# A change to a kernel

A Trainium2 kernel in raw Bass. Each change is traced through the code before it is run; then its result is given, and at the end why.

## The inputs

From the reference program:

~~~python
D_MODEL = 1024
BATCH = 1
SEQ = 512
DEPTH = 1
BLOCK = 128
EPS = 1e-6
MLA_HEADS = 8
MLA_NOPE = 64
MLA_ROPE = 32
MLA_V = 64
MLA_KV_RANK = 256
ROPE_THETA = 10000.0
DIL_PATTERNS = ((128, 1), (512, 4), (2048, 16))
N_DIL_GROUPS = 3
DIL_HEADS = 8
DIL_HEAD_DIM = 64
N_EXPERT_GROUPS = 4
EXPERTS_PER_GROUP = 8
N_EXPERTS = N_EXPERT_GROUPS * EXPERTS_PER_GROUP
TOP_K_EXPERT = 2
D_FF_EXPERT = 256
MLA_Q_COLS = MLA_HEADS * (MLA_NOPE + MLA_ROPE)
DIL_COLS = 3 * N_DIL_GROUPS * DIL_HEADS * DIL_HEAD_DIM
GATE_COLS = 2 * D_MODEL
IN_COLS = MLA_Q_COLS + MLA_KV_RANK + MLA_ROPE + DIL_COLS + GATE_COLS
DEPTH_2 = 2
HEAD_DIM = 64
MOBA_HEADS = 8
SB_HEADS = 8
MOBA_WIDTH = MOBA_HEADS * HEAD_DIM
SB_WIDTH = SB_HEADS * HEAD_DIM
ATTN_IN = 3 * (MOBA_WIDTH + SB_WIDTH)
ATTN_OUT = MOBA_WIDTH + SB_WIDTH
MOBA_BLOCK = 256
MOBA_TOPK = 3
MOBA_Q_CHUNK = 32
SB_Q_BLOCK = 128
ROPE_THETA_2 = 500000.0
ROPE_DIMS = HEAD_DIM // 4
GDN_HEADS = 8
GDN_HEAD_DIM = 128
GDN_CONV = 4
def setup_inputs(seed=0):
    out = dict(first_inputs(seed))
    for name, value in second_inputs(seed + 1).items():
        if name != "x":
            out[name + "_2"] = value
    return out
def setup_inputs(seed=0):
    import zlib
    import numpy as np
    out = dict(_drawn_inputs(seed))
    spreads = {}
    factors = {'norm_attn': 4.388,
     'b_gate': 8.0,
     'norm_ckv': 5.895,
     'q_norm_mla': 8.0,
     'k_norm_mla': 8.0,
     'q_norm_dil': 8.0,
     'k_norm_dil': 5.146,
     'b_router_group': 59.16,
     'b_router_expert': 21.522,
     'norm_mix_g_2': 3.19,
     'norm_ffn_g_2': 13.592,
     'gdn_norm_g_2': 26.694,
     'norm_ffn': 5.57}
    for name, (base, spread) in spreads.items():
        noise = np.random.default_rng([zlib.crc32(name.encode()), seed]).standard_normal(out[name].shape)
        drawn = base * np.exp(spread * noise) if base else spread * noise
        out[name] = jnp.asarray(drawn.astype(out[name].dtype))
    for name, factor in factors.items():
        out[name] = (out[name] * factor).astype(out[name].dtype)
    return out
~~~

## The kernel

This version passes the check below. Parts that the changes do not touch are left out, as marked.

~~~python
from contextlib import ExitStack
import numpy as np
import concourse.bass as bass
from concourse import mybir
F32 = mybir.dt.float32
F32R = mybir.dt.float32r
I32 = mybir.dt.int32
U32 = mybir.dt.uint32
ALU = mybir.AluOpType
ACT = mybir.ActivationFunctionType
AX = mybir.AxisListType
P = 128
S = 512
NT = S // P
# ... lines 15 to 17 left out
NEG = -1e30
MLA_H, NOPE, ROPE, MLA_V, KV_RANK = 8, 64, 32, 64, 256
MLA_D = NOPE + ROPE
GROUPS, DIL_H, HD = 3, 8, 64
# ... lines 22 to 24 left out
NE = N_GRP * PER_GRP
FF = 256
CAP = 64
NPAIR = NE // 2 + 8
NOVER = 2 * NPAIR - NE
MOE_WIDTH = 2560 + 8 * D
H = 8
# ... lines 32 to 42 left out
C_GATE = C_DIL + 3 * GROUPS * DIL_H * HD
def constants():
    r = np.arange(P)
    part, col = r[:, None], r[None, :]
    chunk = part // CHUNK == col // CHUNK
    strip = np.zeros((P, 31), np.float32)
    strip[:, 15] = 1
    i, j = r[:, None], np.arange(2 * P)[None, :]
    delta = i + P - j
    far = -NEG
    dist0 = np.where((delta >= 0) & (delta <= P), delta, far)
    dist1 = np.where(col <= part, (part - col) * DIL[1], far)
    same = (part - col) % (DIL[2] // STRIDE) == 0
    dist2 = np.where(same & (col <= part), (part - col) * STRIDE, far)
    levels = [((col >> l) % 2 == 1) & ((part >> l) % 2 == 0) & (col >> (l + 1) == part >> (l + 1))
              for l in range(LEVELS)]
    half, half2 = ROPE // 2, ROPE2 // 2
    f1 = np.float32(10000.0) ** (-np.arange(half, dtype=np.float32) / np.float32(half))
    f2 = np.float32(500000.0) ** (-np.arange(half2, dtype=np.float32) * np.float32(2.0) / np.float32(ROPE2))
    parts = {
        "ident": np.eye(P), "ones": np.ones((P, P)),
        "before": part < col,
        "chunk_upto": chunk & (part <= col),
        "chunk_all": chunk,
# ... lines 67 to 73 stand in the diff
        "freq1": np.tile(f1, (P, 1)), "freq2": np.tile(f2, (P, 1)),
        "expert": np.tile(np.arange(NE), (P, 1)), "group": np.tile(np.arange(8), (P, 1)),
        "block": np.tile(np.arange(NPAIR), (P, 1)),
        "thresholds": np.tile(CAP * np.arange(1, S // CAP), (P, 1)),
        "token": r[:, None] + P * np.arange(NT)[None, :],
        "dist0": dist0, "dist1": dist1, "dist2": dist2,
        "slot": np.tile(np.arange(P), (P, 1)),
    }
    at, n, out = {}, 0, []
    for name, a in parts.items():
        a = np.asarray(a, np.float32)
        at[name] = (n, a.shape[1])
        n += a.shape[1]
        out.append(a)
    return np.ascontiguousarray(np.concatenate(out, 1)), at
def offsets(widths):
    out, at = {}, 0
# ... lines 91 to 98 left out
class Count:
    def __init__(self, k, engine, name):
        self.k, self.engine, self.n, self.base = k, engine, 0, 0
        self.sem = k.semaphore(name)
        k.counts.append(self)
    def one(self):
        self.n += 1
        self.k.recent[self.engine] = (self.sem, self.n)
        return self.sem, 1
    def at(self, i):
        return self.sem, self.base + i
    def last(self):
        return self.sem, self.n
class Chunk:
    def __init__(self, slot, kt, n, src):
        self.slot, self.src, self.kt = slot, src, kt
        self.prev, self.freed = slot.held, []
        self.w = slot.buf[:, 0:kt * n].rearrange("p (k n) -> p k n", k=kt)
        slot.count += 16
        self.ready = (slot.sem, slot.count)
        slot.held = self
class Slot:
    def __init__(self, buf, sem, marks=()):
        self.buf, self.sem, self.count = buf, sem, 0
        self.held = self
        self.freed = list(marks)
class Weights:
    def __init__(self, slots):
        self.slots = slots
# ... lines 128 to 131 left out
class Unit:
    def __init__(self, k, i, chunk):
        self.i, self.chunk, self.kt = i, chunk, chunk.kt
        self.hi, self.lo = k.splits[i % len(k.splits)]
class Block:
    def __init__(self, k, i, chunk, k0, n):
        self.i, self.chunk, self.k0, self.kt, self.n = i, chunk, k0, chunk.kt, n
        self.hi, self.lo = (t[:, 0:chunk.kt * n].rearrange("p (k n) -> p k n", n=n) for t in k.wide[i % 3])
class Kernel:
    def __init__(self, nc, ctx, io, at):
        self.nc, self.ctx, self.io, self.at_ = nc, ctx, io, at
        self.areas, self.stage = [ctx], 0
        self.counts, self.recent = [], {}
        self.squared = Count(self, "ACT", "squared")
        self.rooted = Count(self, "ACT", "rooted")
        self.shifted = Count(self, "ACT", "shifted")
        self.act_copied = Count(self, "ACT", "act_copied")
        self.exped = Count(self, "ACT", "exped")
        self.gained = Count(self, "ACT", "gained")
# ... lines 151 to 159 stand in the diff
        self.h_inv = Count(self, "DVE", "h_inv")
        self.h_hi = Count(self, "ACT", "h_hi")
        self.h_rows = Count(self, "DVE", "h_rows")
        self.h_lo = Count(self, "DVE", "h_lo")
        self.totalled = Count(self, "DVE", "totalled")
        self.folded = Count(self, "POOL", "folded")
        self.pool_lo = Count(self, "POOL", "pool_lo")
        self.pool_units = 0
        self.scaled = Count(self, "DVE", "scaled")
        self.inverted = Count(self, "DVE", "inverted")
        self.reduced = Count(self, "DVE", "reduced")
        self.normed = Count(self, "DVE", "normed")
        self.maxed = Count(self, "DVE", "maxed")
        self.biased = Count(self, "DVE", "biased")
        self.dve_copied = Count(self, "DVE", "dve_copied")
        self.evacuated = Count(self, "DVE", "evacuated")
# ... lines 176 to 181 left out
        self.dve_step = Count(self, "DVE", "dve_step")
        self.block_hi = Count(self, "ACT", "block_hi")
        self.block_lo = Count(self, "DVE", "block_lo")
        self.early_lo = Count(self, "POOL", "early_lo")
        self.used = Count(self, "PE", "used")
        self.summed = Count(self, "PE", "summed")
        self.projected = Count(self, "PE", "projected")
        self.turned = Count(self, "PE", "turned")
        self.scored = Count(self, "PE", "scored")
        self.weighed = Count(self, "PE", "weighed")
        self.finished = Count(self, "PE", "finished")
        self.product = Count(self, "PE", "product")
        self.mod_turned = Count(self, "PE", "mod_turned")
# ... lines 195 to 200 stand in the diff
        self.weight_slots = [Slot(self.sb(f"weights{i}", [P, 2048]), self.semaphore(f"weights{i}_in"))
                             for i in range(4)]
        self.weights = Weights(list(self.weight_slots))
        self.scr = [self.sb(f"scratch{i}", [P, 512]) for i in range(13)]
        self.xT = self.sb("xT", [P, KD, S])
        self.mod = self.sb("mod", [P, 2, 6, KD])
        self.cols = self.sb("cols", [P, sum(n for _, n in COLS.values())])
    def semaphore(self, name):
        return self.ctx.enter_context(self.nc.semaphore(name))
# ... lines 210 to 220 left out
    def next_stage(self):
        self.pool_units = 0
        for c in self.counts:
            c.base = c.n
    def meet(self):
        nc = self.nc
        for engine in (nc.tensor, nc.scalar, nc.vector, nc.gpsimd):
# ... lines 228 to 236 left out
    def const(self, name, rows=P):
        a, n = self.at_[name]
        first = self.at_["dist0"][0]
        if a >= first:
            a -= first
            return self.mixed[:, 0, :][0:rows, a:a + n]
        return self.consts[0:rows, a:a + n]
# ... lines 244 to 247 left out
def padded_tiles(k, row):
    both = (k.mixed[:, row:row + 4, :].rearrange("p a t -> p (a t)"), k.arena[:, 0:4 * S])
    return [both[i // 2][:, i % 2 * H * P:(i % 2 + 1) * H * P].rearrange("p (h t) -> p h t", h=H) for i in range(NT)]
EVEN, ODD = (slice(0, HD), slice(0, H, 2)), (slice(HD, P), slice(1, H, 2))
def heads_of(view, heads):
    return view.rearrange("p (h d) -> p h d", h=heads)
# ... lines 254 to 259 left out
def split_hi_act(k, u):
    act = k.nc.scalar
    act.wait_ge(*u.chunk.ready)
    if u.i >= len(k.splits):
        act.wait_ge(*k.product.at(u.i - len(k.splits) + 1))
    act.copy(u.hi[:, 0:u.kt, :], u.chunk.w).then_inc(*k.hi.one())
# ... lines 266 to 283 left out
def block_hi_act(k, b, free=None):
    act = k.nc.scalar
    act.wait_ge(*b.chunk.ready)
    if free:
        act.wait_ge(*free)
    act.copy(b.hi, b.chunk.w).then_inc(*k.block_hi.one())
# ... lines 290 to 294 left out
    b.ready = k.block_lo.last()
# ... lines 296 to 300 left out
    b.ready = k.early_lo.last()
# ... lines 302 to 308 left out
def block_pe(k, b, i, bank, tokens):
    if i == 0:
        k.nc.tensor.wait_ge(*b.ready)
    for kk in range(b.kt):
        mm = block_rows_pe(k, b, kk, bank, tokens, b.k0 + kk == KD - 1)
# ... lines 314 to 317 left out
def first_blocks_pe(k, blocks, banks, tokens):
    pe = k.nc.tensor
    for b in blocks:
        pe.wait_ge(*b.ready)
# ... lines 322 to 344 left out
        for x, bank in ((u, banks[0]), (v, banks[1])):
# ... lines 346 to 350 left out
        for x, bank in ((u, banks[0]), (v, banks[1])):
# ... lines 352 to 366 left out
        mm = pe.matmul(bank[:], u.hi[:, kk, :], act[1][:, kk, :], start=False, stop=kk == KD - 1)
    mm.then_inc(*k.product.one())
def split_product_pe(k, u, act, bank, first=True, last=True, rows=None):
# ... lines 370 to 376 left out
        mm = pe.matmul(bank[:], u.lo[:, kk, :], act[0][:, kk, :], start=False, stop=last and kk == u.kt - 1)
    mm.then_inc(*k.product.one())
def first_norm(k, gain, arrived, blocks):
    act, pe = k.nc.scalar, k.nc.tensor
    for kk in range(KD):
# ... lines 382 to 384 left out
        act.activation(k.scr[kk % 4][:], k.xT[:, kk, :], ACT.Square).then_inc(*k.exped.one())
        pe.wait_ge(*k.exped.at(kk + 1))
# ... lines 387 to 417 left out
def norm_root_act(k, ready):
    act = k.nc.scalar
    act.wait_ge(*ready)
    act.activation(k.scr[4][:], k.bank[3][:], ACT.Sqrt, bias=k.eps[:, 0:1], scale=1.0 / D).then_inc(*k.h_root.one())
def norm_shift_act(k, shift, split):
    act = k.nc.scalar
    for kk in range(KD):
        act.wait_ge(*k.h_rows.at(kk + 1))
        if shift is None:
            act.copy(split[0][:, kk, :], k.scr[5 + kk % 4][:]).then_inc(*k.h_hi.one())
# ... lines 428 to 483 left out
def head_square_act(k, t, src, heads, width, ready):
    act = k.nc.scalar
    act.wait_ge(*ready)
    if t >= 3:
        act.wait_ge(*k.reduced.at(t - 2))
    act.activation(heads_of(k.scr[t % 3][:, 0:heads * width], heads), src, ACT.Square).then_inc(*k.squared.one())
def head_root_act(k, t, heads, width):
    act = k.nc.scalar
    act.wait_ge(*k.reduced.at(t + 1))
    ss = k.sums[:, t % 4, 0:heads]
    act.activation(ss, ss, ACT.Sqrt, bias=k.eps[:, 0:1], scale=1.0 / width).then_inc(*k.rooted.one())
def head_sum_dve(k, t, heads, width):
    dve = k.nc.vector
    dve.wait_ge(*k.squared.at(t + 1))
    dve.tensor_reduce(k.sums[:, t % 4, 0:heads], heads_of(k.scr[t % 3][:, 0:heads * width], heads), AX.X, ALU.add
                      ).then_inc(*k.reduced.one())
def head_scale_dve(k, t, src, heads, width, out):
    dve = k.nc.vector
    ss = k.sums[:, t % 4, 0:heads]
    dve.wait_ge(*k.rooted.at(t + 1))
# ... lines 504 to 520 left out
class Job:
    def __init__(self, tile, h, query, keys, scale, values, negmax, den, slope=None, mask=None):
        self.slope, self.mask = slope, mask
        self.tile, self.h, self.query, self.keys, self.scale = tile, h, query, keys, scale
        self.values, self.negmax, self.den = values, negmax, den
        self.n = keys.shape[-1]
# ... lines 527 to 642 left out
class Piece:
    def __init__(self, k, layer, c, acc=None):
        self.layer, self.c, self.acc, self.half = layer, c, acc, None
        self.i = k.mod_pieces
        k.mod_pieces += 1
        self.chunk = k.mod_weights.plan(k.io["ada_w_2"][layer], c * MOD_W, MOD_W)
# ... lines 649 to 718 left out
        mm = pe.matmul(k.bank[7][:, p.c * n + j:p.c * n + j + 1], acc[:, j * P:(j + 1) * P],
                       k.const("ones")[:, 0:1], start=True, stop=True)
# ... lines 721 to 780 left out
    k.col = {name: k.cols[:, i:i + n] for name, (i, n) in COLS.items()}
# ... lines 782 to 790 left out
    k.mixed = k.sb("mixed", [P, KD, S])
# ... lines 792 to 810 left out
        for f, (turn, add) in enumerate(((0.0, 0.0), (0.25, two_pi / 4))):
# ... lines 812 to 857 left out
def dilated_project_act(k, g, blocks, queries, kt, v):
    act = k.nc.scalar
    for t in range(48 + 1):
# ... lines 861 to 872 left out
        if n is not None and n < 8:
            part, i = n // 4, n % 4
# ... lines 875 to 903 left out
def dilated(k, plans, after):
# ... lines 905 to 917 left out
    for g in range(GROUPS):
        blocks = plans[g]
# ... lines 920 to 940 left out
        following = plans[g + 1] if g + 1 < GROUPS else after
# ... lines 942 to 957 left out
    for n, ready in enumerate((k.act_copied, k.dve_copied)):
# ... lines 959 to 965 left out
        mm = pe.transpose(k.bank[3][0:DIL_H, i * P:(i + 1) * P], coef[:, i * DIL_H:(i + 1) * DIL_H], k.const("ident"))
# ... lines 967 to 969 left out
        at = (2 * NT + i) * DIL_H
        mm = pe.matmul(k.bank[2][:, at:at + DIL_H], t8[:, 2, i * P:(i + 1) * P], eye, start=True, stop=True)
# ... lines 972 to 981 left out
        bank = k.bank[(0, 1, 3, 4)[i]]
# ... lines 983 to 1000 left out
def combine_dve(k, outs, t8, e, coef):
    dve = k.nc.vector
    n = NT * DIL_H
    low, part = k.scr[11][:, 0:n], k.scr[12][:, 0:GROUPS * n]
# ... lines 1005 to 1207 left out
    turned, tmp = heads_of(k.scr[11][:, 0:NT * ROPE], NT), k.scr[8]
# ... lines 1209 to 1237 left out
def mla(k, blocks, latent):
# ... lines 1239 to 1251 left out
    bias = k.scr[7][:, 0:NT]
# ... lines 1253 to 1268 left out
    k.arena = k.sb("arena", [P, 24 * S])
# ... lines 1270 to 1408 left out
def project_mixed(k, w, gate):
    k.open_area()
    k.split_area(4)
    mixed = k.pair("mixed", KD)
# ... lines 1413 to 1419 left out
class Step:
    def __init__(self, pair, j, slot, units, wait_out):
        self.pair, self.j, self.slot, self.units, self.wait_out = pair, j, slot, units, wait_out
# ... lines 1423 to 1425 left out
    for s, st in enumerate(steps):
# ... lines 1427 to 1451 left out
def swiglu_act(k, steps, hid):
    act = k.nc.scalar
    pairs = 0
    for s in range(len(steps)):
# ... lines 1456 to 1460 left out
        if steps[s].pair:
            st = steps[s]
# ... lines 1463 to 1471 left out
def swiglu_dve(k, steps, hid, gate, mod):
    dve = k.nc.vector
    pairs = outs = 0
    for s in range(len(steps)):
# ... lines 1476 to 1478 left out
        if True:
            st = steps[s]
# ... lines 1481 to 1559 left out
def router_pe(k, r):
# ... lines 1561 to 1564 left out
        mm = pe.matmul(k.bank[3][0:nl, :], k.router[:, kk, :], k.hT[:, kk, :], start=kk == 0, stop=kk == KD - 1)
# ... lines 1566 to 1568 left out
        mm = pe.transpose(k.bank[4][:, i * nl:(i + 1) * nl], k.scr[8][0:nl, i * P:(i + 1) * P],
                          k.const("ident", nl)[:, 0:nl])
# ... lines 1571 to 1577 left out
        mm = pe.matmul(tally[0:NE, 0:1], r.both[:, i, :], k.const("ones")[:, 0:1], start=i == 0, stop=i == NT - 1)
    mm.then_inc(*k.scored.one())
    pe.wait_ge(*k.reduced.at(1))
    before = k.const("before", NE)[:, 0:NE]
# ... lines 1582 to 1591 left out
        mm = pe.matmul(k.bank[7][:, 0:NPAIR], r.in_slot[:, n, :], r.in_tile[:, n, :], start=n == 0, stop=n == 2 * NT - 1)
# ... lines 1593 to 1599 left out
def router_dve(k, r):
# ... lines 1601 to 1607 left out
    bias = k.rows[:, first:first + nl].unsqueeze(1).to_broadcast([P, NT, nl])
# ... lines 1609 to 1713 left out
class Routes:
    def __init__(self, L):
        self.L, self.used = L, 0
        nl = N_GRP + NE
        self.logits = self.take(NT * nl).rearrange("p (t n) -> p t n", t=NT)
        self.g8 = self.take(NT * 8).rearrange("p (t n) -> p t n", t=NT)
        self.top = self.take(NT * 8).rearrange("p (t n) -> p t n", t=NT)
        self.idx = self.take(NT * 8, U32).rearrange("p (t n) -> p t n", t=NT)
        self.pick = self.take(2 * NT).rearrange("p (n t) -> p n t", n=2)
        self.onehot = self.take(2 * NT * NE).rearrange("p (n t e) -> p n t e", n=2, t=NT)
        self.both = self.take(NT * NE).rearrange("p (t e) -> p t e", t=NT)
        self.place = self.take(NT * NE).rearrange("p (t e) -> p t e", t=NT)
        self.tmp = self.take(NT * NE).rearrange("p (t e) -> p t e", t=NT)
        self.stat = self.take(8 * NT).rearrange("p (n t) -> p n t", n=8)
        self.slotf, self.sloti = self.take(2 * NT), self.take(2 * NT, I32)
        self.blocks = self.take(11 + NOVER)
        self.over_row, self.tokens = self.take(NOVER, I32), self.take(NPAIR, I32)
        self.slot_row = self.take(P)
        self.tilei, self.withini = self.take(2 * NT, I32), self.take(2 * NT, I32)
        self.tilef, self.withinf = self.take(2 * NT), self.take(2 * NT)
        self.in_slot = self.take(2 * NT * P).rearrange("p (q n) -> p q n", q=2 * NT)
        self.in_tile = self.take(2 * NT * NPAIR).rearrange("p (q n) -> p q n", q=2 * NT)
        self.xb = [self.take(D) for _ in range(3)]
        self.xbT = [self.take(D) for _ in range(2)]
        self.yb = [self.take(D) for _ in range(3)]
# ... lines 1739 to 1742 left out
class Load:
    def __init__(self, slot, w, kt, block):
        self.slot, self.prev, self.freed = slot, slot.held, []
        self.flat = slot.buf[:, 0:2048]
        self.w = self.flat.rearrange("p (k n) -> p k n", k=kt)
        self.over = block - NE
        self.src = (w[block].rearrange("(p k) n -> p (k n)", k=kt) if block < NE else
                    w.rearrange("e (p k) n -> (e p) (k n)", k=kt))
        self.late = self.over >= 0
        if self.late:
            slot.late_count += 16
            self.sem, self.ready = slot.late_sem, (slot.late_sem, slot.late_count)
        else:
            slot.count += 16
            self.sem, self.ready = slot.sem, (slot.sem, slot.count)
        slot.held = self
class Pair:
    def __init__(self, p):
        self.p = p
# ... lines 1762 to 1806 left out
def experts_pe(k, r, pairs):
    pe = k.nc.tensor
    for s in range(NPAIR + 3):
# ... lines 1810 to 1821 left out
        if 0 <= p < NPAIR:
            pe.wait_ge(*k.gained.at(p + 1))
            pe.wait_ge(*k.normed.at(p + 1))
            if p >= 1:
                pe.wait_ge(*k.evacuated.at(p))
            for bank, loads, done in ((k.bank[2], pairs[p].gate, k.projected), (k.bank[3], pairs[p].up, k.scored)):
                pe.wait_ge(*loads[0].ready)
                pe.wait_ge(*loads[1].ready)
# ... lines 1830 to 1838 left out
        if 0 <= p < NPAIR:
            pe.wait_ge(*k.evacuated.at(p + 1))
            if p >= 1:
                pe.wait_ge(*k.mixed_in.at(p))
# ... lines 1843 to 1845 left out
            mm.then_inc(*k.finished.one())
        p = s - 3
        if 0 <= p < NPAIR:
            pe.wait_ge(*k.mixed_in.at(p + 1))
            pe.wait_ge(*pairs[p].down[0].ready)
            pe.wait_ge(*pairs[p].down[1].ready)
            he = k.scr[p % 3]
            for half in range(2):
                if p >= 1:
                    pe.wait_ge(*(k.dve_copied.at(p) if half == 0 else k.act_copied.at(p)))
# ... lines 1856 to 1860 left out
                mm.then_inc(*(k.product if half == 0 else k.weighed).one())
            for ld in pairs[p].down:
                ld.freed = [k.weighed.last()]
def experts_act(k, r):
    act = k.nc.scalar
    for s in range(NPAIR + 3):
        p = s
        if p < NPAIR:
            act.wait_ge(*k.turned.at(2 * p + 1))
            if p >= 2:
                act.wait_ge(*k.scored.at(p - 1))
            act.copy(r.xbT[p % 2][:, 0:512], k.bank[0][:]).then_inc(*k.gained.one())
        p = s - 1
        if 0 <= p < NPAIR:
            act.wait_ge(*k.projected.at(p + 1))
            if p >= 3:
                act.wait_ge(*k.weighed.at(p - 2))
            act.activation(k.scr[p % 3][:, 0:FF].rearrange("t (k p) -> t k p", k=2),
                           k.bank[2][:, 0:FF].rearrange("t (p k) -> t k p", k=2), ACT.Silu).then_inc(*k.rooted.one())
        p = s - 2
        if 0 <= p < NPAIR:
            act.wait_ge(*k.finished.at(p + 1))
            act.copy(k.scr[p % 3][:, FF:2 * FF], k.bank[4][:, 0:FF]).then_inc(*k.mixed_in.one())
        p = s - 3
        if 0 <= p < NPAIR:
            act.wait_ge(*k.weighed.at(p + 1))
            if p >= 3:
                act.wait_ge(k.tile_out[p % 3], 16 * (p // 3))
            act.copy(r.yb[p % 3][:, 512:1024], k.bank[6][:]).then_inc(*k.act_copied.one())
def experts_dve(k, r):
    dve = k.nc.vector
    for s in range(NPAIR + 3):
        p = s
        if p < NPAIR:
            dve.wait_ge(*k.turned.at(2 * p + 2))
            if p >= 2:
                dve.wait_ge(*k.scored.at(p - 1))
            dve.tensor_copy(r.xbT[p % 2][:, 512:1024], k.bank[1][:]).then_inc(*k.normed.one())
        p = s - 1
        if 0 <= p < NPAIR:
            he = k.scr[p % 3][:, 0:FF].rearrange("t (k p) -> t k p", k=2)
            dve.wait_ge(*k.rooted.at(p + 1))
            dve.wait_ge(*k.scored.at(p + 1))
            dve.tensor_tensor(he, he, k.bank[3][:, 0:FF].rearrange("t (p k) -> t k p", k=2), ALU.mult
                              ).then_inc(*k.evacuated.one())
# ... lines 1906 to 1937 left out
def collect_sum_dve(k, i):
# ... lines 1939 to 1941 left out
    for half in range(2):
        n = 2 * i + half
        acc, part = k.scr[10][:, i * P:(i + 1) * P], k.scr[9][:, 0:P]
        dve.wait_ge(*k.squared.at(n + 1))
        dve.tensor_reduce(acc if half == 0 else part, k.scr[11 + n % 2][:].rearrange("p (a t) -> p t a", a=4), AX.X,
                          ALU.add).then_inc(*k.reduced.one())
    dve.wait_ge(*k.reduced.last())
    dve.tensor_tensor(acc, acc, part, ALU.add).then_inc(*k.totalled.one())
def collect_act(k):
    act = k.nc.scalar
    for n in range(2 * NT):
        i, half = n // 2, n % 2
        act.wait_ge(*k.added.at(n + 1))
        if n >= 2:
            act.wait_ge(*k.reduced.at(n - 1))
# ... lines 1957 to 1969 left out
def open_moe(k):
# ... lines 1971 to 1975 left out
    for i, slot in enumerate(k.expert_slots):
        slot.late_sem, slot.late_count = k.semaphore(f"late_weights{i}_in"), 0
# ... lines 1978 to 2023 left out
def groups_project_pe(k, blocks, wide):
# ... lines 2025 to 2038 left out
    for m, b in enumerate(wide):
        pe.wait_ge(*b.ready)
# ... lines 2041 to 2048 left out
def groups_project_act(k, blocks, va, qb, kb, vb):
    act = k.nc.scalar
    for t in range(64 + 32 + 1):
# ... lines 2052 to 2054 left out
        if n is not None:
            act.wait_ge(*k.projected.at(n + 1))
            if n < 8:
                if n >= 4:
                    act.wait_ge(*k.turned.at(n - 3))
                act.copy(k.scr[n % 4][:], k.bank[n][:]).then_inc(*k.shifted.one())
            else:
                act.copy((va, vb)[n // 4 - 2][:, n % 4, :], k.bank[n % 8][:]).then_inc(*k.shifted.one())
# ... lines 2063 to 2073 left out
def groups_project_dve(k, blocks, queries, ka):
    dve = k.nc.vector
    for t in range(88):
# ... lines 2077 to 2079 left out
        if n is not None and n < 8:
            dve.wait_ge(*k.turned.at(n + 1))
            src = k.bank[n][:].rearrange("p (a t) -> p a t", a=4)
            if n < 4:
                rows, heads = EVEN
                dve.wait_ge(*k.padded_pool.last())
# ... lines 2086 to 2088 left out
            else:
                dve.tensor_copy(ka[:, :, n % 4 * P:(n % 4 + 1) * P], src).then_inc(*k.dve_copied.one())
def plan_groups(k):
    w_in = k.io["attn_w_in_2"]
    blocks = [b for n, part in enumerate(TOKEN_PARTS) for b in plan_blocks(k, w_in, part * 512, 512, first=4 * n)]
    wide = [Block(k, 16 + 4 * n + m, k.weights.plan(w_in, part * 512 + m * P, P), 0, P)
            for n, part in enumerate((3, 4)) for m in range(4)]
    return blocks, wide
def groups_project(k, blocks, wide, queries, ka, va, qb, kb, vb):
    groups_project_act(k, blocks + wide, va, qb, kb, vb)
    groups_project_dve(k, blocks + wide, queries, ka)
    groups_project_pe(k, blocks, wide)
    groups_project_pool(k)
    load_weights_sp(k, [b.chunk for b in blocks + wide])
    k.meet()
def pad_queries(k, q, padded):
    pool, act, dve = k.nc.gpsimd, k.nc.scalar, k.nc.vector
# ... lines 2106 to 2222 stand in the diff
    groups_project(k, blocks, wide, queries, ka, va, qb, kb, vb)
    jobs = [Job(i, h, queries[i][:, h, :], ka[:, h // 2, 0:(i + 1) * P],
                HD ** -0.5, [va[:, b, h * HD:(h + 1) * HD] for b in range(i + 1)], k.negmax_t[:, i, h:h + 1],
                k.den[:, i, h:h + 1], mask=(k.const("causal"), i * P))
            for i in range(NT) for h in range(H)]
    attention_pe(k, jobs, True)
    attention_act(k, jobs, True, k.mixed[:, 0:4, :])
    attention_dve(k, jobs, True)
# ... lines 2231 to 2239 stand in the diff
    return a.rearrange("p (h t) -> p h t", h=HG)
def block(s, hh):
    return s[:, hh * P:(hh + 1) * P]
class Gates:
    def __init__(self, k):
        self.ab = [k.sb(f"ab{n}", [P, KD, 2 * H], F32R) for n in range(2)]
        both = k.sb("gate_pairs", [P, 2, NT, 2 * H])
        self.x, self.t = both[:, 0, :, :], both[:, 1, :, :]
        col = k.sb("gate_cols", [P, 5, NT, H])
        self.g, self.beta, self.gcum, self.bexp, self.kdec = (col[:, j, :, :] for j in range(5))
        own = k.sb("key_cols", [P, 6, NT, HG])
        self.ln, self.lrk, self.rk, self.bk, self.bek, self.kd = (own[:, j, :, :] for j in range(6))
def flat(a):
    return a.rearrange("p t h -> p (t h)")
def gates_pe(k, gt, h):
    pe = k.nc.tensor
    bank = k.bank[6]
    pe.wait_ge(*k.scaled.at(1))
    for kk in range(KD):
        for term, (a, b) in enumerate(((0, 0), (0, 1), (1, 0))):
# ... lines 2260 to 2263 left out
    pe.wait_ge(*k.mixed_in.at(1))
    for i in range(NT):
        mm = pe.transpose(bank[:, i * 2 * H:(i + 1) * 2 * H], k.scr[9][0:2 * H, i * P:(i + 1) * P],
                          k.const("ident", 2 * H)[:, 0:2 * H])
# ... lines 2268 to 2274 left out
def gates_act(k, gt, ch):
    act = k.nc.scalar
    step = k.act_step
    act.wait_ge(*ch.ready)
    act.copy(gt.ab[0][:], ch.w).then_inc(*k.gained.one())
    yield
    act.wait_ge(*k.projected.at(1))
    act.copy(k.scr[9][0:2 * H, :], k.bank[6][0:2 * H, :]).then_inc(*k.mixed_in.one())
# ... lines 2283 to 2286 left out
    act.activation(gt.t, gt.t, ACT.Exp, scale=-1.0).then_inc(*step.one())
    act.wait_ge(*step.last())
    act.activation(gt.t, gt.t, ACT.Ln, bias=1.0)
    act.activation(k.row["a_log"], k.row["a_log"], ACT.Exp).then_inc(*k.exped.one())
# ... lines 2291 to 2294 left out
    act.activation(gt.bexp, gt.bexp, ACT.Exp).then_inc(*k.exped.one())
    yield
def gates_dve(k, gt, ch):
# ... lines 2298 to 2309 left out
    dve.wait_ge(*k.exped.at(1))
# ... lines 2311 to 2324 left out
def channels_pe(k, units, h, hg, other):
    pe = k.nc.tensor
    for s in range(NCH + 4):
        if s < NCH:
            if s >= 4:
                pe.wait_ge(*k.evacuated.at(s - 3))
# ... lines 2331 to 2337 left out
        if 0 <= n < NCH:
# ... lines 2339 to 2341 left out
            else:
                pe.wait_ge(*k.rooted.at(n + 1))
# ... lines 2344 to 2347 left out
            elif n < 2 * HG:
                if n == HG:
                    pe.wait_ge(*k.reduced.at(1))
# ... lines 2351 to 2355 left out
            if n >= HG:
                src = k.heads[1][:, n - HG, :] if n < 2 * HG else acc
                if n >= HG + 2:
                    pe.wait_ge(*k.act_copied.at(n - HG - 1))
# ... lines 2360 to 2362 left out
def channels_act(k, units, gt, tok, hg, other):
# ... lines 2364 to 2367 left out
    for s in range(NCH + 4):
        n = s
        if n < NCH:
            acc = k.scr[n % 6]
            part, hh = n // HG, n % HG
            act.wait_ge(*k.evacuated.at(n + 1))
            if part == 2:
                act.activation(acc[:], acc[:], ACT.Silu).then_inc(*k.rooted.one())
            else:
                act.activation(k.heads[part][:, hh, :], acc[:], ACT.Silu).then_inc(*k.rooted.one())
                act.wait_ge(*k.rooted.at(n + 1))
                act.activation(acc[:], k.heads[part][:, hh, :], ACT.Square).then_inc(*k.squared.one())
# ... lines 2380 to 2384 left out
        if HG <= n < NCH:
            act.wait_ge(*k.turned.at(n - HG + 1))
            act.copy(tok[n // HG - 1][:, :, n % HG * P:(n % HG + 1) * P],
                     k.bank[4 + n % 2][:].rearrange("p (i d) -> p i d", i=NT)).then_inc(*k.act_copied.one())
# ... lines 2389 to 2395 left out
        acc, bank = k.scr[n % 6], k.bank[n % 4]
# ... lines 2397 to 2414 left out
def query_rows_dve(k, hg):
# ... lines 2416 to 2418 left out
    if hg == 0:
        dve.tensor_scalar(rows, sums, EPS * GD, EPS * EPS * GD, ALU.mult, ALU.add).then_inc(*k.reduced.one())
    else:
        dve.scalar_tensor_tensor(out=rows, in0=sums, scalar=EPS * GD, in1=rows, op0=ALU.mult, op1=ALU.add
                                 ).then_inc(*k.reduced.one())
def lengths_act(k, gt):
    act = k.nc.scalar
    act.wait_ge(*k.summed.at(2 * HG))
    act.activation(flat(gt.ln), k.bank[7][:, 0:NT * HG], ACT.Ln, bias=k.eps[:, 0:1]).then_inc(*k.shifted.one())
    act.wait_ge(*k.shifted.at(1))
    act.activation(flat(gt.rk), flat(gt.ln), ACT.Exp, scale=-0.5).then_inc(*k.shifted.one())
def lengths_dve(k, gt, hg):
# ... lines 2431 to 2435 left out
    if hg == 0:
        dve.wait_ge(*k.exped.at(2))
    for out, col in ((gt.bk, gt.beta), (gt.bek, gt.bexp), (gt.kd, gt.kdec)):
        last = dve.tensor_tensor(out, col[:, :, hs], gt.rk, ALU.mult)
# ... lines 2440 to 2454 left out
class Lane:
    def __init__(self, k, engine, name, events):
        self.c, self.events = Count(k, engine, name), events
# ... lines 2458 to 2460 left out
    def at(self, i, event):
        return self.c.at(i // 2 * len(self.events) + self.events.index(event) + 1)
class Part:
    def __init__(self, k, part, n):
        self.pe, self.act, self.dve, self.pool = (
            Lane(k, engine, f"{engine}_{part}{n}".lower(), EVENTS[part][engine]) if engine in EVENTS[part] else None
            for engine in ("PE", "ACT", "DVE", "POOL"))
class Tile:
    def __init__(self, k, i, hg, big):
        self.i, self.hg, n = i, hg, i % 2
        self.tok = slice(i * P, (i + 1) * P)
        self.hs = slice(hg * HG, (hg + 1) * HG)
        mine = big[13 * n:13 * n + 13]
        self.erow, self.kb, self.xn, self.am, self.low, self.u, self.w = mine[:7]
        self.dec, self.at, self.xt = mine[7 + 3 * (i // 2):10 + 3 * (i // 2)]
        self.ends = k.ends[i]
        self.a, self.b, self.c, self.d = k.bank[4 * n:4 * n + 4]
        self.begin, self.level, self.end = k.lanes[n]
# ... lines 2479 to 2484 left out
        mm = pe.matmul(bank[:, hh * P:(hh + 1) * P], left(hh), right(hh), start=True, stop=True)
    return mm
def begin_pe(k, t, gt):
# ... lines 2488 to 2501 left out
    four(pe, t.c, lambda hh: kT[:, hh, t.tok], lambda hh: qT[:, hh, t.tok]).then_inc(*t.begin.pe.done(i, "qb"))
# ... lines 2503 to 2507 left out
        mm = pe.transpose(t.b[:, hh * P:(hh + 1) * P], block(t.xt, hh), k.const("ident"))
# ... lines 2509 to 2526 left out
def end_pe(k, t, following, before, ktok, vtok, state):
# ... lines 2528 to 2530 left out
    pe.wait_ge(*t.level.pool.at(i, "vb"))
    if following:
        pe.wait_ge(*following.begin.dve.at(i + 2, "attn"))
# ... lines 2534 to 2538 left out
    four(pe, t.c, lambda hh: block(t.kb, hh), lambda hh: block(t.xt, hh)).then_inc(*t.end.pe.done(i, "w"))
# ... lines 2540 to 2567 left out
    for hh in range(HG):
        mm = pe.matmul(t.a[:, hh * P:(hh + 1) * P], block(t.u, hh), block(t.dec, hh), start=False, stop=True,
                       skip_group_check=True)
# ... lines 2571 to 2626 left out
    dve.tensor_tensor(t.at[:], t.at[:], t.a[:], ALU.mult).then_inc(*t.begin.dve.done(i, "at"))
# ... lines 2628 to 2631 left out
    dve.tensor_tensor(grouped(t.xt[:]), over_heads(k.const("ident")), grouped(t.xt[:]), ALU.subtract
                      ).then_inc(*t.begin.dve.done(i, "xt0"))
# ... lines 2634 to 2658 left out
def end_dve(k, t, state):
# ... lines 2660 to 2662 left out
    for cc in range(2):
# ... lines 2664 to 2670 left out
        for hh in range(HG):
            st = dve.scalar_tensor_tensor(out=state[:, hh, :], in0=state[:, hh, :],
# ... lines 2673 to 2850 left out
        k.h, k.mixed = k.pair("h", KD), k.sb("mixed", [P, KD, S])
        open_scores(k)
        blocks, wide = plan_groups(k)
# ... lines 2854 to 2860 left out
        k.mixed = k.sb("mixed", [P, KD, S])
# ... lines 2862 to 2871 left out
def kernel(**inputs):
# ... lines 2873 to 2875 left out
    table, at = constants()
# ... lines 2877 to 2901 left out
    io = {n: nc.dram_tensor(n, v.shape, mybir.dt.from_np(v.dtype), kind="ExternalInput").ap()
# ... lines 2903 to 2907 left out
~~~

## The check

Each version is built for the chip and then run in the instruction-level simulator with its race detector on. The run must end, and the outputs must be finite and agree with the reference within bounds. A version can fail by a data race, a semaphore race, a deadlock, NaN or inf, wrong values, a read of memory that it has not written, or a refusal by the build. The simulator fills memory that was never written with NaN and refuses most reads of bytes that still belong to an earlier tile.

## Change 1, to the kernel above

~~~diff
--- before.py
+++ after.py
@@ -67,7 +67,6 @@
         "neg_from": -(part >= col).astype(np.float32),
         "neg_ones": -np.ones((P, P)),
         "neg_before": -(part < col).astype(np.float32),
-        "sb_mask": np.where(part < col, 0.0, NEG),
         "causal": np.where(col <= part, 0.0, NEG),
         "levels": np.concatenate(levels, 1),
         "strip": strip,
@@ -151,9 +150,9 @@
         self.hi = Count(self, "ACT", "hi")
         self.sined = Count(self, "ACT", "sined")
         self.mixed_in = Count(self, "ACT", "mixed_in")
-        self.padded_act = Count(self, "ACT", "padded_act")
         self.padded_dve = Count(self, "DVE", "padded_dve")
         self.padded_pool = Count(self, "POOL", "padded_pool")
+        self.padded_act = Count(self, "ACT", "padded_act")
         self.act_step = Count(self, "ACT", "act_step")
         self.h_sum = Count(self, "PE", "h_sum")
         self.h_root = Count(self, "ACT", "h_root")
@@ -195,6 +194,7 @@
         self.pe_step = Count(self, "PE", "pe_step")
         self.roped = Count(self, "POOL", "roped")
         self.pool_summed = Count(self, "POOL", "pool_summed")
+        self.bounded = Count(self, "POOL", "bounded")
         self.pool_rows = Count(self, "POOL", "pool_rows")
         self.pool_step = Count(self, "POOL", "pool_step")
         self.bank = [ctx.enter_context(nc.psum_tensor(f"bank{i}", [P, 512], F32)) for i in range(8)]
@@ -2106,117 +2106,164 @@
     pool.memset(padded[0:HD, 1, :], 0.0).then_inc(*k.padded_pool.one())
     dve.memset(padded[HD:P, 0, :], 0.0).then_inc(*k.padded_dve.one())
     act.copy(padded[0:HD, 0, :], q[0:HD, 0, :]).then_inc(*k.padded_act.one())
-    dve.tensor_copy(padded[HD:P, 1, :], q[HD:P, 0, :]).then_inc(*k.padded_dve.one())
-    act.copy(padded[0:HD, 2:H:2, :], q[0:HD, 1:4, :]).then_inc(*k.padded_act.one())
-    pool.memset(padded[0:HD, 3:H:2, :], 0.0)
-    pool.memset(padded[HD:P, 2:H:2, :], 0.0)
+    act.copy(padded[HD:P, 1, :], q[HD:P, 0, :]).then_inc(*k.padded_act.one())
+    pool.memset(padded[0:HD, 3:H:2, :], 0.0).then_inc(*k.padded_pool.one())
+    pool.memset(padded[HD:P, 2:H:2, :], 0.0).then_inc(*k.padded_pool.one())
+    pool.tensor_copy(padded[0:HD, 2:H:2, :], q[0:HD, 1:4, :]).then_inc(*k.padded_pool.one())
     pool.tensor_copy(padded[HD:P, 3:H:2, :], q[HD:P, 1:4, :]).then_inc(*k.padded_pool.one())
-STICK = (3, 2, 1, 0)
-def stick_pe(k, padded, kb, vb, o):
+STICK = (2, 0, 1, 3, 4)
+SIGN = -2 ** 31
+STICK_BANK = (2, 3, 4, 0, 1)
+SUMS = {"mask2": 1, "mask0": 2, "mask1": 3, "later2": 4, "later1": 5, "mask3": 6, "mask4": 7}
+class Stick:
+    def __init__(self, k, padded, kb, vb):
+        self.padded, self.kb, self.vb = padded, kb, vb
+        self.u = [k.arena[:, j * S:(j + 1) * S] for j in (0, 1)] + [k.scr[0][:]] + [
+            k.arena[:, j * S:(j + 1) * S] for j in (2, 3)]
+        self.both = k.arena[:, 0:2 * S].rearrange("p (a n) -> p a n", a=2)
+        self.w = [k.scr[1 + b] for b in range(5)]
+        self.bank = [k.bank[b] for b in STICK_BANK]
+    def weights(self, a, i):
+        if i == 0:
+            return self.w[3 + a][:]
+        if i == 2:
+            return self.w[2][:, a * 2 * P:(a + 1) * 2 * P]
+        return self.w[a][:, 0:3 * P] if i == 1 else self.w[a][:, 3 * P:4 * P]
+def diagonal(b, t):
+    blocks = t.rearrange("p (c n) -> p c n", c=4)
+    return blocks[:, 0:1, :] if b > 2 else blocks[:, 0:4:2, :] if b == 2 else blocks[:, 0:4:3, :]
+def over_blocks(b, table):
+    return table.unsqueeze(1).to_broadcast([P, 1 if b > 2 else 2, P])
+def stick_place(p, b):
+    return 5 * p + STICK.index(b) + 1
+def stick_scores_pe(k, st, p, b):
     pe = k.nc.tensor
-    for s in range(H + 2):
-        h = s
-        if h in (0, 2):
-            pe.wait_ge(*k.padded_pool.at(h // 2 + 1))
-            pe.wait_ge(*k.padded_act.at(h // 2 + 1))
-            pe.wait_ge(*k.padded_dve.at(2))
-        if h < H:
-            for j in STICK:
-                if h >= 1:
-                    pe.wait_ge(*k.reduced.at(4 * h - j))
-                pe.matmul(k.bank[j][:, 0:S - j * P], kb[:, h // 2, j * P:(j + 1) * P], padded[:, h, j * P:S],
-                          start=True, stop=True).then_inc(*k.scored.one())
-        h = s - 1
-        if 0 <= h < H:
-            for i in range(NT):
-                n, m = S - i * P, 4 * h + i
-                bank = k.bank[4 + m % 3]
-                pe.wait_ge(*k.reduced.at(4 * h + NT))
-                if m >= 3:
-                    pe.wait_ge(*k.act_copied.at(m - 2))
-                pe.matmul(bank[:, 0:n], kb[:, h // 2, i * P:(i + 1) * P], padded[:, h, i * P:S],
-                          start=True, stop=False)
-                pe.matmul(bank[:, 0:P], k.const("ident"), k.const("sb_mask"), start=False, stop=False)
-                mm = pe.matmul(bank[:, 0:n], k.const("neg_from"), k.scr[4 * (h % 3) + i][:, 0:n], start=False,
-                               stop=i == NT - 1)
-                if i < NT - 1:
-                    mm = pe.matmul(bank[:, P:n], k.const("neg_before" if i else "neg_ones"),
-                                   k.scr[4 * (h % 3) + i + 1][:, 0:n - P], start=False, stop=True)
-                mm.then_inc(*k.turned.one())
-        h = s - 2
-        if 0 <= h < H:
-            pe.wait_ge(*k.act_copied.at(4 * h + NT))
-            if h >= 1:
-                pe.wait_ge(*k.evacuated.at(h))
-            for q in range(NT):
-                for i in range(q + 1):
-                    mm = pe.matmul(k.bank[7][:, q * HD:(q + 1) * HD],
-                                   k.scr[4 * (h % 3) + i][:, (q - i) * P:(q - i + 1) * P],
-                                   vb[:, i, h * HD:(h + 1) * HD], start=i == 0, stop=i == q)
-            mm.then_inc(*k.weighed.one())
-    pe.wait_ge(*k.evacuated.at(H))
+    if p >= 1:
+        pe.wait_ge(*k.act_copied.at(stick_place(p - 1, b)))
+    keys = lambda j: st.kb[:, p, j * P:(j + 1) * P]
+    bank = st.bank[b]
+    if b == 2:
+        mm = pe.matmul(bank[:].rearrange("p (a n) -> p a n", a=2), keys(2), st.padded[:, 2 * p:2 * p + 2, 2 * P:S],
+                       start=True, stop=True)
+    elif b > 2:
+        mm = pe.matmul(bank[:], keys(0), st.padded[:, 2 * p + b - 3, :], start=True, stop=True)
+    else:
+        pe.matmul(bank[:, 3 * P:S], keys(3), st.padded[:, 2 * p + b, 3 * P:S], start=True, stop=True)
+        mm = pe.matmul(bank[:, 0:3 * P], keys(1), st.padded[:, 2 * p + b, P:S], start=False, stop=True,
+                       skip_group_check=True)
+    mm.then_inc(*k.scored.one())
+def stick_sums_pe(k, st, p, b):
+    pe = k.nc.tensor
+    bank = st.bank[b]
+    ready = {2: "later2", 0: "later1", 1: "later1", 3: "mask3", 4: "mask4"}[b]
+    pe.wait_ge(*k.reduced.at(7 * p + SUMS[ready]))
+    pe.matmul(bank[:], k.const("neg_from"), st.u[b], start=False, stop=False, skip_group_check=True)
+    if b == 2:
+        mm = pe.matmul(bank[:].rearrange("p (a n) -> p a n", a=2)[:, :, P:2 * P], k.const("neg_before"),
+                       st.both[:, :, 3 * P:S], start=False, stop=True, skip_group_check=True)
+    elif b > 2:
+        mm = pe.matmul(bank[:, P:S], k.const("neg_ones"), st.both[:, b - 3, 0:3 * P], start=False, stop=True,
+                       skip_group_check=True)
+    else:
+        mm = pe.matmul(bank[:, P:3 * P], k.const("neg_before"), st.u[2][:, b * 2 * P:(b + 1) * 2 * P], start=False,
+                       stop=True, skip_group_check=True)
+    mm.then_inc(*k.turned.one())
+def stick_weigh_pe(k, st, p):
+    pe = k.nc.tensor
+    out = k.bank[5 + p % 2]
+    if p >= 2:
+        pe.wait_ge(*k.evacuated.at(p - 1))
+    for b in STICK:
+        pe.wait_ge(*k.bounded.at(stick_place(p, b)))
     for i in range(NT):
-        for j in range(4):
-            mm = pe.transpose(k.bank[i][:, j * P:(j + 1) * P], o[:, i, j * P:(j + 1) * P], k.const("ident"))
-        mm.then_inc(*k.finished.one())
-def stick_act(k):
+        for a in range(2):
+            h = 2 * p + a
+            mm = pe.matmul(out[a * HD:(a + 1) * HD, i * P:S], st.vb[:, i, h * HD:(h + 1) * HD], st.weights(a, i),
+                           start=i == 0, stop=i == NT - 1, skip_group_check=True)
+    mm.then_inc(*k.weighed.one())
+def stick_pe(k, st):
+    pe = k.nc.tensor
+    pe.wait_ge(*k.padded_pool.at(1))
+    pe.wait_ge(*k.padded_dve.at(1))
+    pe.wait_ge(*k.padded_act.at(2))
+    for b in STICK:
+        stick_scores_pe(k, st, 0, b)
+    for p in range(H // 2):
+        following = list(STICK) if p + 1 < H // 2 else []
+        for n, b in enumerate(STICK):
+            stick_sums_pe(k, st, p, b)
+            if p == 0 and n == 2:
+                pe.wait_ge(*k.padded_pool.at(5))
+            if n >= 2:
+                for f in following[n - 2:n - 1]:
+                    stick_scores_pe(k, st, p + 1, f)
+        for f in following[3:]:
+            stick_scores_pe(k, st, p + 1, f)
+        stick_weigh_pe(k, st, p)
+def stick_act(k, st):
     act = k.nc.scalar
-    for s in range(H + 1):
-        h = s
-        if h < H:
-            for j in STICK:
-                n, u = S - j * P, k.scr[4 * (h % 3) + j]
-                act.wait_ge(*k.maxed.at(4 * h + NT - j))
-                act.activation(u[:, 0:n], u[:, 0:n], ACT.Exp).then_inc(*k.exped.one())
-            for j in STICK:
-                n, u = S - j * P, k.scr[4 * (h % 3) + j]
-                act.wait_ge(*k.exped.at(4 * h + NT - j))
-                act.activation(u[:, 0:n], u[:, 0:n], ACT.Ln, bias=1.0).then_inc(*k.rooted.one())
-        h = s - 1
-        if h >= 0:
-            for i in range(NT):
-                n, m = S - i * P, 4 * h + i
-                act.wait_ge(*k.turned.at(m + 1))
-                act.activation(k.scr[4 * (h % 3) + i][:, 0:n], k.bank[4 + m % 3][:, 0:n], ACT.Exp
-                               ).then_inc(*k.act_copied.one())
-    for i in range(NT):
-        act.wait_ge(*k.finished.at(i + 1))
-        act.copy(k.mixed[:, 4:8, i * P:(i + 1) * P], k.bank[i][:].rearrange("p (a t) -> p a t", a=4)
-                 ).then_inc(*k.mixed_in.one())
-def stick_dve(k, o):
-    dve = k.nc.vector
-    for s in range(H + 2):
-        h = s
-        if h < H:
-            for j in STICK:
-                n, u, z = S - j * P, k.scr[4 * (h % 3) + j], k.bank[j]
-                dve.wait_ge(*k.scored.at(4 * h + NT - j))
-                if h >= 3:
-                    dve.wait_ge(*k.weighed.at(h - 2))
-                dve.tensor_scalar(u[:, 0:n], z[:, 0:n], 0.0, None, ALU.max).then_inc(*k.dve_step.one())
-                dve.wait_ge(*k.dve_step.last())
-                dve.scalar_tensor_tensor(out=u[:, 0:n], in0=u[:, 0:n], scalar=-2.0, in1=z[:, 0:n], op0=ALU.mult,
-                                         op1=ALU.add).then_inc(*k.maxed.one())
-            for j in STICK:
-                n, u, z = S - j * P, k.scr[4 * (h % 3) + j], k.bank[j]
-                dve.wait_ge(*k.rooted.at(4 * h + NT - j))
-                dve.scalar_tensor_tensor(out=u[:, 0:n], in0=z[:, 0:n], scalar=0.0, in1=u[:, 0:n], op0=ALU.max,
-                                         op1=ALU.add).then_inc(*k.dve_step.one())
-                dve.wait_ge(*k.dve_step.last())
-                if j in (1, 2):
-                    dve.wait_ge(*k.reduced.last())
-                    dve.tensor_tensor(u[:, P:n], u[:, P:n], k.scr[4 * (h % 3) + j + 1][:, 0:n - P], ALU.add
-                                      ).then_inc(*k.dve_step.one())
-                    dve.wait_ge(*k.dve_step.last())
-                dve.tensor_tensor(u[:, 0:P], u[:, 0:P], k.const("before"), ALU.mult).then_inc(*k.reduced.one())
-        h = s - 2
-        if 0 <= h < H:
-            dve.wait_ge(*k.weighed.at(h + 1))
-            dve.tensor_copy(o[:, :, h * HD:(h + 1) * HD], heads_of(k.bank[7][:, 0:NT * HD], NT)
-                            ).then_inc(*k.evacuated.one())
+    def weights_act(p, b):
+        act.wait_ge(*k.turned.at(stick_place(p, b)))
+        if p >= 1:
+            act.wait_ge(*k.weighed.at(p))
+        act.activation(st.w[b][:], st.bank[b][:], ACT.Exp).then_inc(*k.act_copied.one())
+    def powers_act(p, b):
+        act.wait_ge(*k.maxed.at(stick_place(p, b)))
+        act.activation(st.u[b], st.u[b], ACT.Exp).then_inc(*k.exped.one())
+    for p in range(H // 2 + 1):
+        for n in range(7):
+            if p >= 1 and n < 5:
+                weights_act(p - 1, STICK[n])
+            if p < H // 2 and n >= 2:
+                powers_act(p, STICK[n - 2])
+        if p < H // 2:
+            for b in STICK:
+                act.wait_ge(*k.exped.at(stick_place(p, b)))
+                act.activation(st.u[b], st.u[b], ACT.Ln, bias=1.0).then_inc(*k.rooted.one())
+def stick_dve(k, st):
+    dve = k.nc.vector
+    for p in range(H // 2):
+        for b in STICK:
+            dve.wait_ge(*k.scored.at(stick_place(p, b)))
+            if p >= 1:
+                dve.wait_ge(*k.turned.at(stick_place(p - 1, {2: 1, 0: 3, 1: 4, 3: 3, 4: 4}[b])))
+            dve.tensor_scalar(st.u[b].bitcast(I32), st.bank[b][:].bitcast(I32), SIGN, None, ALU.bitwise_or
+                              ).then_inc(*k.maxed.one())
+        if p >= 1:
+            stick_out_dve(k, p - 1)
+        for b in STICK:
+            u = st.u[b]
+            dve.wait_ge(*k.rooted.at(stick_place(p, b)))
+            dve.scalar_tensor_tensor(out=u, in0=st.bank[b][:], scalar=0.0, in1=u, op0=ALU.max, op1=ALU.add
+                                     ).then_inc(*k.dve_step.one())
+            dve.wait_ge(*k.dve_step.last())
+            dve.tensor_tensor(diagonal(b, u), diagonal(b, u), over_blocks(b, k.const("before")), ALU.mult
+                              ).then_inc(*k.reduced.one())
+            if b == 1:
+                second = st.u[2].rearrange("p (a n) -> p a n", a=2)
+                dve.wait_ge(*k.reduced.at(7 * p + SUMS["mask1"]))
+                dve.tensor_tensor(second[:, :, P:2 * P], second[:, :, P:2 * P], st.both[:, :, 3 * P:S], ALU.add
+                                  ).then_inc(*k.reduced.one())
+                dve.wait_ge(*k.reduced.at(7 * p + SUMS["later2"]))
+                dve.tensor_tensor(st.both[:, :, P:3 * P], st.both[:, :, P:3 * P], second, ALU.add
+                                  ).then_inc(*k.reduced.one())
+    stick_out_dve(k, H // 2 - 1)
+def stick_out_dve(k, p):
+    dve = k.nc.vector
+    dve.wait_ge(*k.weighed.at(p + 1))
+    dve.tensor_copy(k.mixed[:, 4 + p, :], k.bank[5 + p % 2][:]).then_inc(*k.evacuated.one())
+def stick_pool(k, st):
+    pool = k.nc.gpsimd
+    pool.wait_ge(*k.padded_pool.last())
+    for p in range(H // 2):
+        for b in STICK:
+            pool.wait_ge(*k.act_copied.at(stick_place(p, b)))
+            w = diagonal(b, st.w[b][:])
+            pool.affine_select(w, w, [[0, 1 if b > 2 else 2], [1, P]], ALU.is_gt, 0.0, base=0, channel_multiplier=-1
+                               ).then_inc(*k.bounded.one())
 def head_groups(k, blocks, wide):
-    o, ka, va, qb, kb, vb = (k.arena[:, j * 4 * S:(j + 1) * 4 * S].rearrange("p (a t) -> p a t", a=4)
-                             for j in range(6))
+    ka, va, qb, kb, vb = (k.arena[:, j * 4 * S:(j + 1) * 4 * S].rearrange("p (a t) -> p a t", a=4)
+                          for j in range(1, 6))
     queries = padded_tiles(k, 4)
     for memory in (k.mixed[:, 4:8, :], k.arena[:, 0:4 * S]):
         k.nc.gpsimd.memset(memory, 0.0).then_inc(*k.padded_pool.one())
@@ -2231,9 +2278,11 @@
     k.meet()
     padded = k.arena[:, 4 * S:12 * S].rearrange("p (h t) -> p h t", h=H)
     pad_queries(k, qb, padded)
-    stick_pe(k, padded, kb, vb, o)
-    stick_act(k)
-    stick_dve(k, o)
+    st = Stick(k, padded, kb, vb)
+    stick_pe(k, st)
+    stick_act(k, st)
+    stick_dve(k, st)
+    stick_pool(k, st)
     k.meet()
 HG = 4
 def grouped(a):
~~~

### Trace

1. The diff, in order.
   - `constants()` drops `sb_mask`.
   - `padded_act` moves in the counter list, and a POOL counter `bounded` is added.
   - `pad_queries` turns a DVE copy into an ACT copy, adds increments and moves a copy to Pool.
   - `stick_pe/act/dve` are rewritten over head pairs p=0..3, with five banks (`STICK_BANK` 2,3,4,0,1), outputs in banks 5/6, u in arena 0..4S and scr[0], and w in scr[1..5].
   - `stick_pool` masks diagonals with `affine_select`.
   - `head_groups` drops `o` and calls the new functions.

2. Constants. `before`, `neg_from`, `neg_before`, `neg_ones` and `ident` remain. `at` recomputes offsets, and `const` uses `at_["dist0"][0]` as its split. Whether an omitted line fixes the table width by number is not visible. The printed uses go through names.

3. Padding counts. The `padded_pool` increments are memset [0:HD,1] → 1, memset odd 3.. → 2, memset even 2.. → 3, and two copies → 4, 5. `padded_dve` is now 1 and `padded_act` is 2. All are relative to `base`, which the counters set in `next_stage`; the two memsets in `head_groups` also increment `padded_pool`. Does `meet()` call `next_stage`? The old code used `padded_pool.at(1)` and `at(2)` after the same `meet`, with the same two memset increments ahead of it, so base is reset there. `padded_pool.last()` reads n, the absolute count.
   Pool's copies write `padded[0:HD,2::2]` and `[HD:P,3::2]`. The memsets cover `[0:HD,3::2]` and `[HD:P,2::2]`. The regions are disjoint. Head 0 low is an ACT copy, head 0 high a DVE memset, head 1 low a Pool memset and head 1 high an ACT copy from partitions HD:P to HD:P. All eight heads are complete.
   PE waits pool 1, dve 1, act 2 before p=0, and pool 5 at p=0, n=2, before `following[0:1]` scores of p=1. Heads 2 and 3 are read only after that.

4. Operands and memory. `padded` is arena 4S..12S, over ka and va; `qb` is j=3 (12S), `kb` 16S, `vb` 20S. The u tiles use arena 0..4S, which held queries tiles 2 and 3 (`padded_tiles` puts `arena[:,0:4*S]` there), finished by the `meet`. `st.both` is `arena[:,0:2S]` as a=2, so it spans u[0] and u[1], the block-3/block-1 tiles. For b>2, `st.both[:, b-3, 0:3P]` is u[b-3]'s columns 0..3P, holding key block 1 (queries P..S).

5. What does each column layout mean? Bank b=0/1 holds block 1 in columns 0:3P (queries 1,2,3) and block 3 in 3P:S (query 3). Diagonal blocks are columns 0 and 3, matched by `0:4:3`. Bank b=2 holds block 2 for heads a=0,1, queries 2,3 each; its diagonals are blocks 0 and 2, matched by `0:4:2`. Banks 3,4 hold block 0, diagonal block 0.
   Suffix sums: later2 adds u3 (query 3) to `second[:,:,P:2P]`, which is block 2 query 3. later1 adds `second` to `both[:,:,P:3P]`, which is block 1 queries 2,3. Block 1 query 1 has nothing later. Correct.

6. Sums on PE. Block 0: `neg_from` over u0, then `neg_ones` over the cumulative block 1+2+3. Correct, as columns P:S are queries 1..3 and `both` 0:3P the same.
   Block 1: `neg_from` over `st.u[b]`, whose columns P:3P have been overwritten by later1 with block 1 + block 2 + block 3. The old code did the same for j=1: u[:,P:n] was augmented, `neg_from` applied to it, and `neg_before` to tile i+1. Together `neg_from` (part>=col) and `neg_before` (part<col) must give own-tail plus all later. With A1=u1+u2+u3, neg_from·A1 + neg_before·A2 = tail(u1) + tail(A2) + head(A2) = tail(u1)+all A2. Correct.
   Block 2 likewise uses A2=u2+u3 and `neg_before` over u3, read from `both[:,:,3P:S]`. Block 0 has no augmentation, hence `neg_ones`. Correct. Block 3 columns 3P:S get only `neg_from`. Correct.

7. Diagonal mask. The u diagonal is multiplied by `before` (part<col), so key < query stays. `neg_from` with matmul lhsT.T: out[m]= -sum over part k>=m. It includes u at m itself, giving z - softplus(z) - later. At masked positions the old `sb_mask` drove the exponent to -1e30. Now the exponent is z minus the tail, which may be positive in z with u zeroed there. Can exp overflow? The score has been scaled by an omitted line; the selection then overwrites with 0.0 through `affine_select`. Predicate: base + (-1)*partition + 1*column > 0 keeps column > partition, matching `part < col`. The pattern [[0,2],[1,P]] matches the two-block view. An inf would need z > 88 in the masked triangle. If these are normed heads of width 64, the scaled score is at most about 8 times the gains, and overflow does not look likely.

8. softplus. Old: exp(z-2max(z,0)) = exp(-|z|). New: bitwise OR with SIGN sets the sign bit, giving -|z|. `SIGN` is -2**31 passed as an immediate with I32 operands. The Trainium skill says an immediate in bit-vector mode is a raw 32-bit pattern; -2^31 is exact in int32. Does the read of PSUM through `bitcast(I32)` break a rule? It is a 4-byte dtype, allowed. Then Ln(1+exp) + max(z,0). Correct.

9. PSUM bits. For b=0: the first matmul `start=True` on 3P:S clears the whole bank's bits and writes 3P:S; the second `start=False` on 0:3P finds bits clear and overwrites. For b=2, b>2, one start over all 512. The sums then use `start=False` and accumulate on set bits. The score needs z to remain untouched while DVE reads: reduced waits cover it. PE sums for b=2 wait later2 (5), after DVE read bank 2 at step 1. For b=3, mask3 (6). b=0 and b=1 wait later1 (5 in `SUMS`).
   `SUMS` gives later2=4, later1=5. Increments in order: mask2 1, mask0 2, mask1 3, later2 4, later1 5, mask3 6, mask4 7. The later2 wait for `reduced.at(7p+3)` is right.
   b=2's sums wait only for later2 (4), while later1 reads `second`: both are reads. b>2 reads `both` after later1. b=2 reads u[3P:S] of `both`, which later1 does not write.

10. Output weighing. `out[a*HD:(a+1)*HD, i*P:S]`, i=0 start on 512 columns, for a=0 and a=1. Each a covers 64 partitions = two quadrants, so the bits are independent. lhsT = vb[:, i, 64 cols] and rhs = weights [P, n]. i=0: w[3+a] 512; i=1: w[a][0:3P] 384; i=2: w[2][a*2P..] 256; i=3: w[a][3P:4P] 128. Widths match i*P:S. Output rows are head-dim with a on the upper half, and `mixed[:,4+p,:]` equals the old transposed o, whose block j holds heads 2j,2j+1. Same layout.

11. Reuse between pairs. DVE writing u[b] at p waits `turned` of p-1: u[2] is read by sums b=2,0,1, last at place 4 of... STICK order 2→1, 0→2, 1→3, 3→4, 4→5. The wait is `stick_place(p-1, {2:1, 0:3, 1:4, 3:3, 4:4}[b])`, where the dict value is a block name. For b=2 name 1 → place 3: last reader of u[2]. For b=0 name 3 → place 4: reader of u[0] via both[0]. For b=1 name 4 → place 5. All covered. w[b] written by ACT at p waits `weighed.at(p)`, the pair p-1. Bank b at scores p+1 waits `act_copied` place(p,b), ACT's read of bank b. DVE's reads precede the sums by `reduced`.

12. Is there a deadlock? PE at p: sums 2, 0, 1, then after n=2 scores(2) of p+1 wait act_copied place 1 of p. ACT reaches weights(p, ·) in its iteration p+1: n=0 weights(2), n=1 weights(0), n=2 weights(1), then powers(p+1, 2). weights(2) needs `turned` 1 and, for p>=1, `weighed.at(p)`, the weigh of pair p-1, which PE issues before its sums of p. At n=2 weights(1) needs `turned` 3, already given. powers(2) needs maxed, from scored: PE issues scores(2) at n=2. n=3: ACT weights(3) needs turned 4: PE sums(3) needs mask3 of p, and DVE finishes its pair p first. n=4 likewise. PE n=3 scores(0), n=4 scores(1), then scores 3,4, then the weigh, which waits `bounded` 5. Pool's `bounded` for 4 needs act_copied 5. ACT reaches n=4 after powers(p+1,0) at n=3, which needs maxed(p+1,0), needing scored(0) issued at PE n=3, and `turned` place 4 at PE n=3 before it. Closed. DVE then does maxed for all five before `stick_out_dve(p-1)`, which needs `weighed`; ACT's powers and weights do not wait on it. PE weigh at p>=2 waits `evacuated.at(p-1)`, from pair p-2, issued by DVE in its iteration p-1. Closed. At p=0 ACT Ln of all needs exped only.

13. Cross-engine order for w diagonals: Pool writes w after act_copied, and PE waits all five `bounded`. ACT rewriting w after `weighed` follows Pool transitively through PE. ACT's read of scr[0] and arena u: the Exp waits maxed and the Ln waits exped. DVE's mask waits dve_step. later2 waits mask1 (3), which on the in-order DVE queue follows mask2 and mask0 in count. mask3 on u[3] is disjoint from later1. Does DVE at p+1 overwrite u[2] while later1 was its own reader? It waits `turned` of place 3, and PE's b=0 sums waited later1. Closed.

14. PSUM bank conflicts. Banks 5/6 outputs: PE writes 5+p%2 while DVE reads the other. Banks 0..4: DVE's maxed read of bank b for p+1 precedes PE's p+1 sums. ACT's Exp of bank b waits `turned`. PE's second-half matmul and DVE are separated by `scored`. Pair p+1 scores for b wait for ACT. Does PE writing bank 4 (b=1) `start=False` sums meet DVE's reading z? mask1 count ≤ later1. Closed. mask4 (7) guards b=4.

15. Legality. `affine_select` is on Pool over SBUF scratch; it reads in place and has one SBUF source. b=2 moving operand `padded[:,2p:2p+2,2P:S]` is 2×256=512. Matmul output to partitions 64..127 with M=64 puts the column tile at 64. `skip_group_check` covers the interleaved groups, and the omitted `end_pe` uses the same flag. The first weigh for a=1 has its own `start`. The bank 0/1 group: first matmul `start=True, stop=True`, second `start=False, skip`. The sums over b=2 and b>2 banks follow a stopped group with the flag set. Is the DVE int32 immediate -2**31 acceptable to the builder? The printed lines do not show otherwise. Mixed rows 4:8 are written by DVE while `queries` tiles in rows 4..7 ended with the `meet`.

16. Forecast. The riskiest new accesses are the in-place suffix sums over u shared by five banks, closed by `reduced.at(7 * p + SUMS[ready])` and the `turned` map, and the unmasked Exp, closed by `affine_select` replacing the diagonal. No fault was found on the printed lines; remaining doubt lies in the signed immediate and Exp range. The version is expected to pass.

Verdict before the run: it passes the check (chance of passing: 77 in 100).

### Result

The version passed the check. It also gave the right result on a Trainium2 chip.

## Why change 1 passed

A near version failed with a data race:

~~~text
RaceCondition: Serialization hazard (Pool instruction with Q7 core 0 reading SBUF partitions 64-79 then Pool instruction with Q7 core 4 reading SBUF partitions 64-79): the earlier instruction is Pool instruction #377 and engine Pool is only synchronized with Pool instructions through #373 when the current instruction issues; two Q7 cores both reading, or both writing, the same 16 SBUF partitions at the same time can corrupt data and hang the Pool engine (seen on trn2 hardware). Make the Pool engine wait for the earlier instruction's completion before it issues the current one.
Earlier instruction:
[cut]
~~~

From that version to this one:

~~~diff
--- before.py
+++ after.py
@@ -2150,5 +2150,6 @@
     else:
         pe.matmul(bank[:, 3 * P:S], keys(3), st.padded[:, 2 * p + b, 3 * P:S], start=True, stop=True)
-        mm = pe.matmul(bank[:, 0:3 * P], keys(1), st.padded[:, 2 * p + b, P:S], start=True, stop=True)
+        mm = pe.matmul(bank[:, 0:3 * P], keys(1), st.padded[:, 2 * p + b, P:S], start=False, stop=True,
+                       skip_group_check=True)
     mm.then_inc(*k.scored.one())
 def stick_sums_pe(k, st, p, b):
@@ -2254,4 +2255,5 @@
 def stick_pool(k, st):
     pool = k.nc.gpsimd
+    pool.wait_ge(*k.padded_pool.last())
     for p in range(H // 2):
         for b in STICK:
~~~

The easiest place to break is the seam on Pool between `pad_queries` and `stick_pool`. The last padding copy, `pool.tensor_copy(padded[HD:P, 3:H:2, :], q[HD:P, 1:4, :])`, starts at partition 64, so its core 0 reads partitions 64-79. The first `pool.affine_select` starts at partition 0, so its core 4 reads them. The message supplies the rule: two Q7 cores reading the same 16 partitions at once can corrupt data and hang Pool. The Trainium skill's GPSIMD page agrees that consecutive Pool instructions are no barrier between cores.

The first select waits only on `act_copied`. That chain runs back through `turned` and `scored` to PE's `padded_pool.at(1)`, the first of five padding instructions. PE's `padded_pool.at(5)` comes only after its third sums, too late for the first select. This fits the near version's message: synchronized through #373, hazard with #377. Likely #373 is the first memset and #377 the last copy, four later, against the first select; the message names neither.

`pool.wait_ge(*k.padded_pool.last())`, absent there, makes Pool wait for all five before the first select.

The trace in hindsight. The forecast was right, but no step tested Pool's select against its own padding copies. Step 3 only says `padded_pool.last()` "reads n, the absolute count"; step 13 covers order between engines. Steps 5, 6, 9, 11 and 12 carry the sums, bits, reuse and deadlock.

Step 9 is false at "wait later2 (5)": `SUMS` gives 4, as its next paragraph states. Step 14 is false at "bank 4 (b=1)": `STICK_BANK` puts b=1 in bank 3, and bank 4 belongs to b=2. Step 11's "last at place 4" for `u[2]` is also false: the last sums that read it are those of b=1 at place 3, as the same step then says. Step 7's "normed heads" bound is a guess on left-out lines; step 3's base reset rests on the left-out `meet`. The result settles the signed immediate, and that Exp range did no harm for the checked inputs.

To carry over. When new Pool work starting at partition 0 follows Pool instructions that start at partition 64, check that Pool itself waits for the last of them before its first instruction; a chain through other engines may reach back only to an earlier count.
